# A change to a kernel

A Trainium2 kernel in raw Bass. Each change is traced through the code before it is run; then its result is given, and at the end why.

## The inputs

From the reference program:

~~~python
D_MODEL = 1024
BATCH = 1
SEQ = 512
DEPTH = 1
N_META = 16
BLOCK_Q = 128
EPS = 1e-6
NEG_INF = -1e30
SSM_WIDTH = D_MODEL // 2
SSM_GROUP = 16
SSM_GROUPS = SSM_WIDTH // SSM_GROUP
SSM_STATE = 64
DT_MIN = 1e-3
DT_MAX = 1e-1
ATT_HEADS = 4
QK_DIM = 64
V_DIM = 2 * QK_DIM
ATT_WIDTH = ATT_HEADS * V_DIM
QK_COLS = ATT_HEADS * 2 * QK_DIM
IN_COLS = SSM_WIDTH + 2 * QK_COLS + ATT_WIDTH + 2 * D_MODEL
SPLITS = (SSM_WIDTH,
          SSM_WIDTH + QK_COLS,
          SSM_WIDTH + 2 * QK_COLS,
          SSM_WIDTH + 2 * QK_COLS + ATT_WIDTH,
          SSM_WIDTH + 2 * QK_COLS + ATT_WIDTH + D_MODEL)
D_FF = ((8 * D_MODEL // 3 + 127) // 128) * 128
CONV_W = 3
DEPTH_2 = 2
GLA_HEADS = 4
GLA_DK = D_MODEL // 2 // GLA_HEADS
GLA_DV = D_MODEL // GLA_HEADS
GLA_GATE_RANK = 16
GLA_TAU = 16.0
GLA_CHUNK = 64
NSA_HEADS = 16
NSA_GROUPS = 4
NSA_HPG = NSA_HEADS // NSA_GROUPS
NSA_HEAD_DIM = D_MODEL // NSA_HEADS
CMP_BLOCK = 32
CMP_STRIDE = 16
CMP_HIDDEN = 256
SLC_BLOCK = 64
def setup_inputs(seed=0):
    out = dict(first_inputs(seed))
    for name, value in second_inputs(seed + 1).items():
        if name != "x":
            out[name + "_2"] = value
    return out
def setup_inputs(seed=0):
    import zlib
    import numpy as np
    out = dict(_drawn_inputs(seed))
    spreads = {}
    factors = {'ssm_a_re': 200.0,
     'ssm_glu_b': 8.0,
     'conv_b': 3.193,
     'gla_norm_g_2': 3.464,
     'nsa_cmp_pe_2': 3.792,
     'ssm_a_im': 10.739,
     'ssm_log_dt': 2.73,
     'ssm_b_re': 11.721,
     'ssm_b_im': 19.061,
     'ssm_c_re': 11.363,
     'ssm_c_im': 14.065}
    for name, (base, spread) in spreads.items():
        noise = np.random.default_rng([zlib.crc32(name.encode()), seed]).standard_normal(out[name].shape)
        drawn = base * np.exp(spread * noise) if base else spread * noise
        out[name] = __import__('jax').numpy.asarray(drawn.astype(out[name].dtype))
    for name, factor in factors.items():
        out[name] = (out[name] * factor).astype(out[name].dtype)
    return out
~~~

## The kernel

This version passes the check below. Parts that the changes do not touch are left out, as marked.

~~~python
from contextlib import ExitStack, contextmanager
import math
import numpy as np
import concourse.bass as bass
from concourse import mybir
F32 = mybir.dt.float32
I32 = mybir.dt.int32
U32 = mybir.dt.uint32
ALU = mybir.AluOpType
ACT = mybir.ActivationFunctionType
AX = mybir.AxisListType
P = 128
D = 1024
KD = D // P
SEQ = 512
META = 16
T1 = SEQ + META
HALF = T1 // 2
TT = SEQ // P
EPS = 1e-6
LN_EPS = 1e-5
# ... lines 22 to 29 left out
GH = 4
NH = 16
NG = 4
NCMP = 31
# ... lines 34 to 39 stand in the diff
    eye = np.eye(P, dtype=np.float32)
    c["ident"] = eye
    half = np.zeros((P, P), np.float32)
    half[:64, :64] = half[64:, 64:] = 1 / 64
    c["mean64"] = half
# ... lines 45 to 71 left out
    s["cos"], s["sin"] = rope(np.arange(SEQ))
    s["coscmp"], s["sincmp"] = rope(end)
    swap = np.zeros((P, P), np.float32)
    for b in (0, 64):
        for k in range(8):
# ... lines 77 to 86 stand in the diff
        for n in names:
            w = d[n].shape[1]
            out[n] = (at, at + w)
            at += w
# ... lines 91 to 98 left out
        ins.then_inc(self.sem, 1)
        self.eng.wait_ge(self.sem, self.n)
class Weights:
    def __init__(self, ring, landed, used):
# ... lines 103 to 108 stand in the diff
        self.total[n % RING] += 16 * len(parts)
        self.target.append(self.total[n % RING])
        return n
    def slot(self, n):
        return self.ring[:, n % RING, :]
    def retire(self, n, ins):
        ins.then_inc(self.used, 1)
        self.n_used += 1
        self.free[n] = (self.used, self.n_used)
    def retired_by(self, n, sem, value):
        self.free[n] = (sem, value)
# ... lines 120 to 129 stand in the diff
def slab_view(k, w):
    return lambda s: s[:, 0:k * w].rearrange("p (k w) -> p k w", k=k)
def tile_of(v, r=P):
    return v[0:r]
TILES1 = [(P, t, META + P * t) for t in range(TT)] + [(META, TT, 0)]
TILES2 = [(P, t, P * t) for t in range(TT)]
HALVES = ((0, HALF), (HALF, T1))
class Program:
    def __init__(self, nc, A, places1, places2, root):
        self.nc, self.A, self.p1, self.p2, self.root, self.stage_sems = nc, A, places1, places2, root, []
        self.ps = root.enter_context(nc.psum_tensor("ps", [P, 8, 512], F32))
# ... lines 141 to 150 stand in the diff
            yield ctx
    def recycle_semaphores(self):
        self.nc.clear_and_free_semaphores(self.stage_sems)
        self.stage_sems = []
        self.nc.all_engine_barrier()
    def sem(self, name):
        s = self.nc.alloc_semaphore(name=name)
        self.stage_sems.append(s)
        return s
    def sems(self, tag, *names):
        return [self.sem(f"{tag}_{x}") for x in names]
    def sb(self, ctx, name, shape, dt=F32):
        return ctx.enter_context(self.nc.sbuf_tensor(name, shape, dt))
    def const(self, which, name):
        a, b = (self.p1 if which == 1 else self.p2)[name]
        return self.A[f"const{which}"][:, a:b]
    def fm_slabs(self, w, c0, n, width=256):
        k = w.shape[0] // P
        return [self.W.add((slab_view(k, width), w[:, c0 + i * width:c0 + (i + 1) * width]
                            .rearrange("(k p) w -> p k w", p=P))) for i in range(n)]
    def tm_slabs(self, w, c0=0):
        return [self.W.add((slab_view(2, D), w[i * 256:(i + 1) * 256, c0:c0 + D]
                            .rearrange("(k p) w -> p k w", p=P))) for i in range(w.shape[0] // 256)]
    def cmp_slabs(self, w):
        return [self.W.add(*[(lambda s, h=h: s[64 * h:64 * h + 64, :].rearrange("p (k w) -> p k w", k=8),
# ... lines 176 to 191 stand in the diff
        self.n_glu = self.fm_slabs(A["ssm_glu_w"][0], 0, 1, 512)
        self.n_so, self.n_ao = [], []
        for i in range(2):
            self.n_so += self.fm_slabs(A["w_ssm_out"][0], i * 512, 1, 512)
            self.n_ao += self.fm_slabs(A["w_att_out"][0], i * 512, 1, 512)
# ... lines 197 to 208 left out
        self.n_moe = [self.moe_slabs(0)]
# ... lines 210 to 217 left out
    def fm_product(self, slab, kt, w, col, rhs, spans, done, m=P):
        v = slab_view(kt, w)(self.W.slot(slab))
        for bank, a, b in spans:
            for k in range(kt):
                ins = self.nc.tensor.matmul(self.ps[0:m, bank, 0:b - a], v[:, k, col:col + m], rhs(k, a, b),
                                            start=(k == 0), stop=(k == kt - 1))
        ins.then_inc(done, 1)
        return ins
    def tm_product(self, pe, slabs, lhsT, done, before=0, bank_free=None):
        n = 2 * len(slabs)
        for i, s in enumerate(slabs):
            self.W.arrived(pe, s)
            v = slab_view(2, D)(self.W.slot(s))
            for kk in range(2):
                k = 2 * i + kk
                for t in range(TT):
# ... lines 234 to 239 left out
                    if k == n - 1:
                        ins.then_inc(done, 1)
# ... lines 242 to 245 left out
    def norm_stage(self, tag, tiles, src, dst, dstT, kind, gam, bet, eps, loads=(), to_dram=None):
        nc, ps, W = self.nc, self.ps, self.W
        with self.new_stage() as ctx:
# ... lines 249 to 253 left out
            loaded, epsset, centred, rs, normed, turned, evac, dve_own, act_own = self.sems(
# ... lines 255 to 257 left out
            def _(act):
# ... lines 259 to 274 left out
                for i, (r, t, c0) in enumerate(tiles):
                    for hf in range(2):
                        act.wait_ge(turned, 2 * i + hf + 1)
                        v = ps[:, (2 * i + hf) % 8, :].rearrange("p (k c) -> p k c", k=4)[:, :, 0:r]
                        nc.scalar.copy(dstT[:, 4 * hf:4 * hf + 4, c0:c0 + r], v).then_inc(evac, 1)
# ... lines 280 to 324 left out
            def _(sp):
                W.send(sp)
                if to_dram is not None:
                    for i, (r, t, c0) in enumerate(tiles):
                        sp.wait_ge(normed, i + 1)
                        sp.dma_start(to_dram[t * P:(t + 1) * P, :], dst[:, t, :]).then_inc(self.out_stored, 16)
                    sp.wait_ge(self.out_stored, 16 * n)
    def s5_prepare(self, m, first_loads):
        nc, ps, W, A = self.nc, self.ps, self.W, self.A
        with self.new_stage() as ctx:
            ident = self.ident
# ... lines 336 to 343 left out
            loaded, par, padded, turned, sin_in, sin_out, own = self.sems(
# ... lines 345 to 362 left out
            def _(act):
                for to, frm in loads:
                    act.dma_start(to, frm).then_inc(loaded, 16)
                act.wait_ge(sin_in, 1)
                nc.scalar.activation(v["sn"], v["r"], ACT.Sin).then_inc(sin_out, 1)
                nc.scalar.activation(v["sh"], v["r"], ACT.Sin, scale=0.5).then_inc(sin_out, 1)
                for i in range(4):
                    act.wait_ge(turned, i + 1)
                    nc.scalar.copy(m["s5m"][:, i, :, :], ps[:, i, :].rearrange("p (t c) -> p t c", t=4))
            @block.vector
            def _(dve):
# ... lines 374 to 379 left out
                def reduce_by(x, parts):
                    src = x
                    for c in parts:
                        link(V.scalar_tensor_tensor(v["r"], v["kf"], -c, src, ALU.mult, ALU.add))
                        src = v["r"]
# ... lines 385 to 444 left out
            def _(pe):
                pe.wait_ge(loaded, 16 * (len(loads) + len(first_loads)))
                pe.wait_ge(padded, 1)
                for i in range(4):
                    for t in range(4):
                        src = bpad[:, i, 4 * t:4 * t + 4].rearrange("p j g c -> p (j g c)") if i < 2 else \
                            cpad[:, i - 2, t].rearrange("p g c -> p (g c)")
                        ins = nc.tensor.transpose(ps[:, i, t * P:(t + 1) * P], src, ident[:])
                    ins.then_inc(turned, 1)
            @block.sync
            def _(sp):
                for to, frm in first_loads:
                    sp.dma_start(to, frm).then_inc(loaded, 16)
                sp.wait_ge(loaded, 16 * (len(loads) + len(first_loads)))
                W.send(sp)
    def project_and_s5(self, m):
        nc, ps, W = self.nc, self.ps, self.W
# ... lines 462 to 565 left out
            def _(sp):
                W.send(sp)
    def qk_norm_stage(self, m):
        nc, ps, W, A = self.nc, self.ps, self.W, self.A
# ... lines 570 to 656 left out
            def _(sp):
                W.send(sp)
    def diff_attention(self, m):
        nc, ps, W = self.nc, self.ps, self.W
        units = [(hd, i) for hd in range(H1) for i in range(TT + 1)]
# ... lines 662 to 772 left out
            def _(sp):
                W.send(sp)
    def mix_stage(self, m):
        nc, ps, W, A = self.nc, self.ps, self.W, self.A
# ... lines 777 to 906 left out
            def _(sp):
                W.send(sp)
    def ffn_stage(self, hT, gT):
        nc, ps, W, A, h = self.nc, self.ps, self.W, self.A, self.h
# ... lines 911 to 985 left out
            def _(sp):
                W.send(sp)
    def first_block(self, stop=None):
        A, sb = self.A, self.sb
        with ExitStack() as ctx:
            m = {"hT": sb(ctx, "hT", [P, KD, T1]), "s5m": sb(ctx, "s5m", [P, 4, 4, P]),
                 "pw": sb(ctx, "pw", [P, 3, PAIRS, SC]), "dcol": sb(ctx, "dcol", [P, 4])}
            with ExitStack() as mid:
                m["qkvT"] = sb(mid, "qkvT", [P, 16, T1])
                m["gateT"] = sb(mid, "gateT", [P, 16, T1])
# ... lines 996 to 1021 left out
    def gla_project(self, m):
        nc, ps, W, A = self.nc, self.ps, self.W, self.A
        with self.new_stage() as ctx:
            sb = self.sb
            xT, qd, kn, kt = m["xT"], m["qd"], m["kn"], m["kt"]
# ... lines 1027 to 1031 left out
            X, mn, e = (sb(ctx, n, [P, GH, SEQ]) for n in ("gl_x", "gl_mn", "gl_e"))
# ... lines 1033 to 1093 left out
            def _(dve):
# ... lines 1095 to 1103 left out
                for hd in range(GH):
# ... lines 1105 to 1110 left out
                    V.tensor_tensor(mn[:, hd].rearrange("p (n t) -> p n t", t=64), c3,
                                    c3[:, :, 63:64].broadcast_to([P, 8, 64]), ALU.subtract).then_inc(dd_done, 1)
                dve.wait_ge(qk_out, 8)
                for hd in range(GH):
                    dve.wait_ge(eb_done, 2 * hd + 2)
                    V.tensor_copy(m["dec"][:, hd, :], e[:, hd].rearrange("p (n t) -> p n t", t=64)[:, :, 63]).then_inc(own, 1)
                    V.scalar_tensor_tensor(qd[:, hd], qd[:, hd], float(P) ** -0.5, e[:, hd], ALU.mult, ALU.mult).then_inc(own, 1)
# ... lines 1118 to 1123 left out
            def _(sp):
                W.send(sp)
    def gla_chunks(self, m):
        nc, ps, W = self.nc, self.ps, self.W
        with self.new_stage() as ctx:
# ... lines 1129 to 1134 left out
            loaded, zeroed, kt_done, kt_out, s_done, s_out, kv_done, st_done, o_done, o_out = self.sems(
                "gc", "loaded", "zeroed", "kt_done", "kt_out", "s_done", "s_out", "kv_done", "st_done", "o_done", "o_out")
            units = [(n, hd) for n in range(8) for hd in range(GH)]
            N = len(units)
            block = ctx.enter_context(nc.Block())
            def rows(n):
                return slice(64 * (n % 2), 64 * (n % 2) + 64)
            @block.tensor
            def _(pe):
# ... lines 1144 to 1148 left out
                for it in range(N + 2):
                    if it < N:
                        n, hd = units[it]
                        c = slice(64 * n, 64 * n + 64)
                        if it >= 2:
                            pe.wait_ge(s_out, it - 1)
# ... lines 1155 to 1162 left out
                    if u >= 0:
                        n, hd = units[u]
                        pe.wait_ge(s_out, u + 1)
# ... lines 1166 to 1176 left out
            def _(act):
                act.dma_start(mask[:], self.const(2, "glamask")).then_inc(loaded, 16)
                for t in range(TT):
                    act.wait_ge(kt_done, t + 1)
                    nc.scalar.copy(ktok[:, t, :], ps[:, t, :]).then_inc(kt_out, 1)
                for t in range(TT):
                    for hd in range(GH):
                        act.wait_ge(o_done, GH * (2 * t + 1) + hd + 1)
                        nc.scalar.copy(o[:, t, 256 * hd:256 * hd + 256], ps[:, 2 + hd, 0:256])\
                            .then_inc(o_out, 1)
            @block.vector
            def _(dve):
                V = nc.vector
                V.memset(S[:], 0.0).then_inc(zeroed, 1)
                dve.wait_ge(zeroed, 1)
                dve.wait_ge(loaded, 16)
                for it in range(N):
# ... lines 1194 to 1197 left out
                    V.copy_predicated(S[rows(n), it % 4, :], mask[rows(n), :].bitcast(U32), ps[rows(n), it % 2, 0:64])\
                        .then_inc(s_out, 1)
# ... lines 1200 to 1210 left out
            def _(sp):
                W.send(sp)
    def gla_out(self, m):
        nc, ps, W, A, h = self.nc, self.ps, self.W, self.A, self.h
        with self.new_stage() as ctx:
# ... lines 1216 to 1221 left out
            loaded, start, rs, o_ready, turned, t_out, y_done, y_out, own, actown = self.sems(
# ... lines 1223 to 1225 left out
            def _(pe):
                for t in range(TT):
                    pe.wait_ge(o_ready, t + 1)
                    for k in range(KD):
                        ins = nc.tensor.transpose(ps[:, 2 * t + k // 4, (k % 4) * P:(k % 4) * P + P], o[:, t, k * P:(k + 1) * P],
                                                  self.ident[:])
                    ins.then_inc(turned, 1)
                pe.wait_ge(t_out, TT)
                self.tm_product(pe, self.n_go, lambda k, t: oT[:, k, P * t:P * (t + 1)], y_done)
            @block.scalar
            def _(act):
                act.dma_start(gn[:], A["gla_norm_g_2"][0].partition_broadcast(P)).then_inc(loaded, 16)
# ... lines 1238 to 1245 left out
                for t in range(TT):
                    act.wait_ge(turned, t + 1)
                    nc.scalar.copy(oT[:, :, P * t:P * (t + 1)],
                                   ps[:, 2 * t:2 * t + 2, :].rearrange("p b (k c) -> p (b k) c", k=4)).then_inc(t_out, 1)
            @block.vector
            def _(dve):
                link = Chain(dve, own)
                V = nc.vector
                V.memset(eps[:], LN_EPS).then_inc(start, 1)
# ... lines 1255 to 1261 left out
                for t in range(TT):
                    dve.wait_ge(y_done, t + 1)
                    x = h[:, t, :].rearrange("p (a c) -> p a c", a=2)
                    V.scalar_tensor_tensor(x, x, ALPHA, ps[:, 2 * t:2 * t + 2, :], ALU.mult, ALU.add).then_inc(y_out, 1)
# ... lines 1266 to 1272 stand in the diff
            wr = sb(ctx, tag + "_wr", [P, KD, NE])
# ... lines 1274 to 1291 stand in the diff
                pe.wait_ge(loaded, 16 * len(loads))
                for t in range(TT):
                    for k in range(KD):
# ... lines 1295 to 1343 stand in the diff
                V = nc.vector
                def rank(dst, x, n, below):
                    link(V.memset(beats[:, :, 0:n, :], 0.0))
                    for c in range(4):
                        for a, b, op in ((0, c, ALU.is_gt), (c + 1, 4, ALU.is_ge)):
                            if a < b:
                                link(V.tensor_tensor(beats[:, c, 0:n, a:b], x[:, :, c:c + 1].broadcast_to([P, n, b - a]),
                                                     x[:, :, a:b], op))
                    for c in range(1, 4):
# ... lines 1353 to 1359 stand in the diff
                rank(by4(sel), by4(biased), 16, 2.0)
# ... lines 1361 to 1404 stand in the diff
                m = {"xT": xT, "qd": sb(gl, "qd", [P, GH, SEQ]), "kn": sb(gl, "kn", [P, GH, SEQ]),
                     "kt": sb(gl, "kt", [P, GH, SEQ]), "v": sb(gl, "gv", [P, TT, D]), "r": sb(gl, "gr", [P, TT, D]),
                     "dec": sb(gl, "dec", [P, GH, 8])}
                self.gla_project(m)
                m["o"] = sb(gl, "go", [P, TT, D])
                self.gla_chunks(m)
# ... lines 1411 to 1421 stand in the diff
            self.norm_stage("l1", TILES2, h, h, xT, "ln", g, b, LN_EPS, loads=ln_loads(0, 1))
            self.nsa(xT)
            if stop == "nsa":
# ... lines 1425 to 1431 stand in the diff
        with ExitStack() as ctx:
            m = {"xT": xT, "qT": sb(ctx, "nqT", [P, KD, SEQ]), "kd": sb(ctx, "nkd", [P, 2, NG, SEQ]),
                 "vsw": sb(ctx, "nvsw", [P, TT, 512]), "gates": sb(ctx, "ngates", [P, TT, 48]),
# ... lines 1435 to 1441 left out
    def nsa_project(self, m):
        nc, ps, W, A = self.nc, self.ps, self.W, self.A
        with self.new_stage() as ctx:
            sb = self.sb
            xT, kd = m["xT"], m["kd"]
            raw = sb(ctx, "np_raw", [P, 2, SEQ])
            t2 = sb(ctx, "np_t2", [P, 2, SEQ])
# ... lines 1449 to 1452 left out
            loaded, pr_done, raw_out, sw_done, rope_done, kc_out, v_done, v_out, g_done, g_out, dup, own, cosd = self.sems(
# ... lines 1454 to 1466 left out
            def _(pe):
# ... lines 1468 to 1510 left out
                ins.then_inc(g_done, 1)
                W.retired_by(self.n_gate, g_done, 1)
            @block.scalar
            def _(act):
                for to, frm in loads:
                    act.dma_start(to, frm).then_inc(loaded, 16)
                for it, (kind, n, i, what) in enumerate(tiles):
                    if kind == "rope":
# ... lines 1519 to 1523 left out
                        nc.scalar.copy(raw[:, r % 2], ps[:, it % 4, :]).then_inc(raw_out, 1)
                for t in range(TT):
                    act.wait_ge(v_done, t + 1)
                    nc.scalar.copy(m["vsw"][:, t, :], ps[:, (6 + t) % 8, :]).then_inc(v_out, 1)
                act.wait_ge(g_done, 1)
# ... lines 1529 to 1531 left out
            def _(dve):
# ... lines 1533 to 1536 left out
                for it, (kind, n, i, what) in enumerate(tiles):
                    if kind == "flat":
                        dve.wait_ge(pr_done, it + 1)
                        src = ps[:, it % 4, :].rearrange("p (n t) -> p n t", t=16)
# ... lines 1541 to 1554 left out
                    V.scalar_tensor_tensor(t2[:, 0], raw[:, s], scale, cos[:], ALU.mult, ALU.mult).then_inc(cosd, 1)
# ... lines 1556 to 1558 left out
                    if what[0] == "q":
                        V.tensor_tensor(m["qT"][:, what[1], :], t2[:, 0], t2[:, 1], ALU.add).then_inc(rope_done, 1)
# ... lines 1561 to 1573 left out
            def _(sp):
                W.send(sp)
                for j in range(2):
                    for i in range(2):
                        sp.wait_ge(rope_done, 8 + 2 * j + i + 1)
                        for g in range(2):
                            a, b = slice(64 * g, 64 * g + 64), slice(64 - 64 * g, 128 - 64 * g)
                            sp.dma_start(kd[b, j, 2 * i + g, :], kd[a, j, 2 * i + g, :]).then_inc(dup, 16)
                sp.wait_ge(dup, 16 * 8)
    def nsa_compress(self, m):
        nc, ps, W, A = self.nc, self.ps, self.W, self.A
        with self.new_stage() as ctx:
# ... lines 1586 to 1591 left out
            t1 = sb(ctx, "cm_t1", [P, 2 * C2])
            cs = sb(ctx, "cm_cs", [P, 2 * NCMP])
            swap = sb(ctx, "cm_swap", [P, P])
            loaded, h_done, h_out, k_done, k_out, sw_done, v_done, v_out, own = self.sems(
# ... lines 1596 to 1604 left out
            def _(pe):
                for kv in range(2):
                    for q in range(4):
# ... lines 1608 to 1610 left out
                        for p8 in range(8):
                            pos = 8 * q + p8
                            half, p16 = divmod(pos, 16)
# ... lines 1614 to 1640 left out
            def _(act):
                for to, frm in loads:
                    act.dma_start(to, frm).then_inc(loaded, 16)
                for kv in range(2):
                    act.wait_ge(h_done, kv + 1)
                    nc.scalar.activation(h1[:, kv].rearrange("p k a c -> p (k a) c"), ps[:, 4 * kv:4 * kv + 4, 0:C2], ACT.Silu)\
                        .then_inc(h_out, 1)
                act.wait_ge(k_done, 1)
                nc.scalar.copy(raw[:], ps[:, 0, 0:2 * C2]).then_inc(k_out, 1)
                act.wait_ge(v_done, 1)
                nc.scalar.copy(m["vc"][:].rearrange("p g d -> p (g d)"), ps[0:NCMP, 1, 0:256]).then_inc(v_out, 1)
            @block.vector
            def _(dve):
# ... lines 1654 to 1657 left out
                def by4(x):
                    return x.rearrange("p (g n) -> p g n", g=4)
# ... lines 1660 to 1667 left out
            def _(sp):
                W.send(sp)
    def nsa_attention(self, m):
        nc, ps, W = self.nc, self.ps, self.W
        with self.new_stage() as ctx:
# ... lines 1673 to 1681 left out
            loaded, s_done, c_read, maxed, exped, w_done, t_done, t_out, o_done, o_out, own = self.sems(
# ... lines 1683 to 1685 left out
            units = [(hd, i) for hd in range(NH) for i in range(TT)]
# ... lines 1687 to 1790 left out
            def _(sp):
                W.send(sp)
    def nsa_out(self, m):
        nc, ps, W, h = self.nc, self.ps, self.W, self.h
# ... lines 1795 to 1798 left out
            def _(pe):
                self.tm_product(pe, self.n_no, lambda k, t: m["xT"][:, k, P * t:P * (t + 1)], y_done)
            @block.vector
            def _(dve):
                for t in range(TT):
                    dve.wait_ge(y_done, t + 1)
                    x = h[:, t, :].rearrange("p (a c) -> p a c", a=2)
                    nc.vector.scalar_tensor_tensor(x, x, ALPHA, ps[:, 2 * t:2 * t + 2, :], ALU.mult, ALU.add).then_inc(y_out, 1)
            @block.sync
            def _(sp):
                W.send(sp)
def build(nc, A, out, places1, places2, stop=None):
# ... lines 1811 to 1819 left out
                def _(sp):
                    for n in range(K.W.sent - RING, K.W.sent):
                        K.W.arrived(sp, n)
# ... lines 1823 to 1830 left out
    arrays, A = {}, {}
# ... lines 1832 to 1836 left out
        A[name] = nc.dram_tensor(f"in_{name}", a.shape, _mybir.dt.from_np(a.dtype), kind="ExternalInput").ap()
# ... lines 1838 to 1841 left out
~~~

## The check

Each version is built for the chip and then run in the instruction-level simulator with its race detector on. The run must end, and the outputs must be finite and agree with the reference within bounds. A version can fail by a data race, a semaphore race, a deadlock, NaN or inf, wrong values, a read of memory that it has not written, or a refusal by the build. The simulator fills memory that was never written with NaN and refuses most reads of bytes that still belong to an earlier tile.

## Change 1, to the kernel above

~~~diff
--- before.py
+++ after.py
@@ -34,6 +34,9 @@
 NE = 16
 ALPHA = 4 ** 0.25
 EG = 4
+NGRP = NE // EG
+NB = SEQ // P + NGRP - 1
+XROW = D + EG
 RING = 6
 def constants():
     c = {}
@@ -77,10 +80,8 @@
             swap[b + k + 8, b + k] = 1
             swap[b + k, b + 8 + k] = 1
     s["swap"] = swap
-    pick = np.zeros((P, NE, P), np.float32)
-    for e in range(NE):
-        pick[e, e] = 1
-    s["pick"] = pick.reshape(P, -1)
+    s["before"] = (np.arange(P)[:, None] < np.arange(P)[None]).astype(np.float32)
+    s["block"] = np.broadcast_to(np.arange(NB, dtype=np.float32), (P, NB))
     c2 = np.concatenate(list(s.values()), 1)
     def places(d, names):
         at, out = 0, {}
@@ -103,6 +104,7 @@
         self.ring, self.landed, self.used = ring, landed, used
         self.parts, self.target, self.total = [], [], [0] * RING
         self.sent, self.n_used, self.free = 0, 0, {}
+        self.held = None
     def add(self, *parts):
         n = len(self.parts)
         self.parts.append(parts)
@@ -120,10 +122,12 @@
     def send(self, sp):
         while self.sent < len(self.parts) and (self.sent < RING or self.sent - RING in self.free):
             n = self.sent
+            if n == self.held:
+                break
             if n >= RING:
                 sp.wait_ge(*self.free[n - RING])
             for view, src in self.parts[n]:
-                sp.dma_start(view(self.slot(n)), src).then_inc(self.landed[n % RING], 16)
+                sp.dma_start(view(self.slot(n)), src() if callable(src) else src).then_inc(self.landed[n % RING], 16)
             self.sent += 1
     def arrived(self, pe, n):
         pe.wait_ge(self.landed[n % RING], self.target[n])
@@ -141,10 +145,14 @@
         self.ring = self.sb(root, "ring", [P, RING, 2048])
         self.ident = self.sb(root, "ident", [P, P])
         self.h = self.sb(root, "h", [P, TT + 1, D])
+        self.x_slots = nc.dram_tensor("x_slots", (NB * P, XROW), F32).ap()
+        self.y_slots = nc.dram_tensor("y_slots", (NB * P, D), F32).ap()
         self.W = Weights(self.ring, self.sems("slab_landed", *range(RING)), self.sem("slab_used"))
         self.out_stored = self.sem("out_stored")
         self.stage_sems = []
+        self.group = [None] * NB
         self.weight_order()
+        self.W.held = self.n_moe[0][0][0]
     @contextmanager
     def new_stage(self):
         with ExitStack() as ctx:
@@ -176,16 +184,22 @@
                               w[i * 512:(i + 1) * 512, :].rearrange("(k p) w -> p k w", p=64)) for h in range(2)])
                 for i in range(4)]
     def moe_slabs(self, l):
-        groups = []
-        for g in range(NE // EG):
-            gu, dn = [], []
-            for e in range(g * EG, g * EG + EG):
-                gu.append((self.fm_slabs(self.A["moe_w_gate_2"][l, e], 0, 1)[0],
-                           self.fm_slabs(self.A["moe_w_up_2"][l, e], 0, 1)[0]))
-            for e in range(g * EG, g * EG + EG):
-                dn += self.tm_slabs(self.A["moe_w_down_2"][l, e])
-            groups.append((gu, dn))
-        return groups
+        units = []
+        for blk in range(NB):
+            for e in range(EG):
+                def expert(name, blk=blk, e=e):
+                    return self.A[name][l][bass.ds(self.group[blk] * EG + e, 1)]
+                slabs = []
+                for half in range(2):
+                    slabs.append(self.W.add(*[
+                        (lambda s, j=j: s.rearrange("p (k w) -> p k w", k=4)[:, :, 256 * j:256 * j + 256],
+                         lambda name=name, half=half, expert=expert: expert(name)[:, 512 * half:512 * half + 512, :]
+                         .rearrange("o (k p) w -> p (o k) w", p=P))
+                        for j, name in enumerate(("moe_w_gate_2", "moe_w_up_2"))]))
+                slabs.append(self.W.add((slab_view(2, D), lambda expert=expert: expert("moe_w_down_2")
+                                         .rearrange("o (k p) w -> p (o k) w", p=P))))
+                units.append(slabs)
+        return units
     def weight_order(self):
         A = self.A
         self.n_in = self.fm_slabs(A["w_in"][0], 0, 16)
@@ -1266,7 +1280,7 @@
             @block.sync
             def _(sp):
                 W.send(sp)
-    def moe_stage(self, tag, groups, xT, pick):
+    def moe_stage(self, tag, units, next_held, xT, first):
         nc, ps, W, A, h = self.nc, self.ps, self.W, self.A, self.h
         with self.new_stage() as ctx:
             sb = self.sb
@@ -1274,18 +1288,32 @@
             br = sb(ctx, tag + "_br", [P, NE])
             s, biased, sel, w, gate = (sb(ctx, f"{tag}_{n}", [P, TT * NE]) for n in ("s", "biased", "sel", "w", "gate"))
             beats = sb(ctx, tag + "_beats", [P, 4, 16, 4])
-            gs = sb(ctx, tag + "_gs", [P, 16])
-            gsel = sb(ctx, tag + "_gsel", [P, 16])
+            gs, gsel, place = (sb(ctx, f"{tag}_{n}", [P, 16]) for n in ("gs", "gsel", "place"))
             ws = sb(ctx, tag + "_ws", [P, 2, TT])
-            gateT = sb(ctx, tag + "_gateT", [NE, SEQ])
-            sg, t1 = (sb(ctx, f"{tag}_{n}", [P, 2, SEQ]) for n in ("sg", "t1"))
-            hT = sb(ctx, tag + "_hT", [P, 2 * EG, SEQ])
-            loaded, lg_done, s_out, gate_done, gt_done, gt_out, gu_done, b_done, sg_out, h_done, y_done, y_out, own = self.sems(
-                tag, "loaded", "lg_done", "s_out", "gate_done", "gt_done", "gt_out", "gu_done", "b_done", "sg_out",
-                "h_done", "y_done", "y_out", "own")
+            before, ones = sb(ctx, tag + "_before", [P, P]), sb(ctx, tag + "_ones", [P, P])
+            count, nblk, first_blk = (sb(ctx, f"{tag}_{n}", [P, NGRP]) for n in ("count", "nblk", "first_blk"))
+            blockno, gidf = sb(ctx, tag + "_blockno", [P, NB]), sb(ctx, tag + "_gidf", [P, NB])
+            gid = sb(ctx, tag + "_gid", [P, NB], I32)
+            slotf = sb(ctx, tag + "_slotf", [P, TT])
+            slot = sb(ctx, tag + "_slot", [P, TT], U32)
+            rows = sb(ctx, tag + "_rows", [P, TT, XROW])
+            xb = sb(ctx, tag + "_xb", [P, 2, XROW])
+            gw = sb(ctx, tag + "_gw", [P, 2, EG])
+            xbT = sb(ctx, tag + "_xbT", [P, 2, KD, P])
+            sg = sb(ctx, tag + "_sg", [P, 2, 256])
+            hb = sb(ctx, tag + "_hb", [P, 2, 256])
+            hT = sb(ctx, tag + "_hT", [P, 2, 2, P])
+            yb = sb(ctx, tag + "_yb", [P, 2, D])
+            yg = sb(ctx, tag + "_yg", [P, TT, D])
+            (loaded, zeroed, ones_set, rows_in, lg_done, s_out, g_done, cum_done, gid_done, slot_done, sent, x_in, xt_done, xt_out,
+             gu_done, sg_out, h_done, t_done, t_out, d_done, y_out, y_stored, y_in, h_out, own) = self.sems(
+                tag, "loaded", "zeroed", "ones_set", "rows_in", "lg_done", "s_out", "g_done", "cum_done", "gid_done", "slot_done",
+                "sent", "x_in", "xt_done", "xt_out", "gu_done", "sg_out", "h_done", "t_done", "t_out", "d_done",
+                "y_out", "y_stored", "y_in", "h_out", "own")
             loads = [(wr[:], A["moe_w_router_2"].rearrange("(k p) e -> p k e", p=P)),
-                     (br[:], A["moe_b_router_2"].partition_broadcast(P))]
-            NGR = len(groups)
+                     (br[:], A["moe_b_router_2"].partition_broadcast(P)),
+                     (before[:], self.const(2, "before")), (blockno[:], self.const(2, "block"))]
+            NU = len(units)
             block = ctx.enter_context(nc.Block())
             @block.tensor
             def _(pe):
@@ -1295,49 +1323,134 @@
                         ins = nc.tensor.matmul(ps[:, 0, NE * t:NE * (t + 1)], xT[:, k, P * t:P * (t + 1)], wr[:, k, :],
                                                start=(k == 0), stop=(k == KD - 1))
                 ins.then_inc(lg_done, 1)
-                pe.wait_ge(gate_done, 1)
-                for t in range(TT):
-                    ins = nc.tensor.transpose(ps[0:NE, 7, P * t:P * (t + 1)], gate[:, NE * t:NE * (t + 1)], self.ident[:])
-                ins.then_inc(gt_done, 1)
-                for g, (gu, dn) in enumerate(groups):
-                    for e, slabs in enumerate(gu):
-                        ee = g * EG + e
-                        for i in range(2):
-                            y = 2 * ee + i
-                            if e == 0 and g:
-                                pe.wait_ge(y_out, TT * (g - 1) + i + 1)
-                            if y >= 2:
-                                pe.wait_ge(h_done, y - 1)
-                            else:
-                                pe.wait_ge(s_out, 1)
-                            b = 2 * (y % 2)
-                            for j, n in enumerate(slabs):
-                                W.arrived(pe, n)
-                                self.fm_product(n, KD, 256, i * P, lambda k, a, c: xT[:, k, a:c], [(b + j, 0, SEQ)], gu_done)
-                                if i == 1:
-                                    W.retired_by(n, gu_done, 2 * y + j + 1)
-                            if i == 0:
-                                if e == 0 and g:
-                                    pe.wait_ge(y_out, TT * (g - 1) + 3)
-                                if ee == 0:
-                                    pe.wait_ge(gt_out, 1)
-                                nc.tensor.matmul(ps[:, 4 + ee % 2, :], pick[:, ee, :], gateT[:], start=True, stop=True)\
-                                    .then_inc(b_done, 1)
-                    pe.wait_ge(h_done, 2 * EG * (g + 1))
-                    if g:
-                        pe.wait_ge(y_out, TT * g)
-                    self.tm_product(pe, dn, lambda k, t: hT[:, k, P * t:P * (t + 1)], y_done, before=TT * g)
+                pe.wait_ge(g_done, 1)
+                pe.wait_ge(ones_set, 1)
+                for t in range(TT):
+                    nc.tensor.matmul(ps[:, 1, 4 * t:4 * t + 4], before[:], gsel[:, 4 * t:4 * t + 4], start=True, stop=(t == 0))
+                    for t2 in range(t):
+                        nc.tensor.matmul(ps[:, 1, 4 * t:4 * t + 4], ones[:], gsel[:, 4 * t2:4 * t2 + 4], start=False,
+                                         stop=(t2 == t - 1))
+                for t in range(TT):
+                    ins = nc.tensor.matmul(ps[:, 1, 16:20], ones[:], gsel[:, 4 * t:4 * t + 4], start=(t == 0), stop=(t == TT - 1))
+                ins.then_inc(cum_done, 1)
+                def turn_x(blk, q):
+                    if q == 0:
+                        pe.wait_ge(x_in, 16 * (blk + 1))
+                    if 2 * blk + q:
+                        pe.wait_ge(xt_out, 2 * blk + q)
+                    for k in range(4):
+                        ins = nc.tensor.transpose(ps[:, 7, P * k:P * (k + 1)], xb[:, blk % 2, P * (4 * q + k):P * (4 * q + k + 1)],
+                                                  self.ident[:])
+                    ins.then_inc(xt_done, 1)
+                turn_x(0, 0)
+                turn_x(0, 1)
+                for it in range(NU + 2):
+                    if it < NU:
+                        blk, e = divmod(it, EG)
+                        if e == 0:
+                            pe.wait_ge(xt_out, 2 * blk + 2)
+                        if it >= 2:
+                            pe.wait_ge(h_done, it - 1)
+                        elif it == 1:
+                            pe.wait_ge(slot_done, 1)
+                        for half in range(2):
+                            n = units[it][half]
+                            W.arrived(pe, n)
+                            v = slab_view(4, 512)(W.slot(n))
+                            for k in range(4):
+                                ins = nc.tensor.matmul(ps[:, it % 2, :], xbT[:, blk % 2, 4 * half + k, :], v[:, k, :],
+                                                       start=(half == 0 and k == 0), stop=(half == 1 and k == 3))
+                            if half == 0:
+                                W.retire(n, ins)
+                        ins.then_inc(gu_done, 1)
+                        W.retired_by(n, gu_done, it + 1)
+                        if e in (1, 2) and blk + 1 < NB:
+                            turn_x(blk + 1, e - 1)
+                    u = it - 1
+                    if 0 <= u < NU:
+                        pe.wait_ge(h_done, u + 1)
+                        if u:
+                            pe.wait_ge(t_out, u)
+                        for k in range(2):
+                            ins = nc.tensor.transpose(ps[:, 2, P * k:P * (k + 1)], hb[:, u % 2, P * k:P * (k + 1)], self.ident[:])
+                        ins.then_inc(t_done, 1)
+                    u = it - 2
+                    if u >= 0:
+                        blk, e = divmod(u, EG)
+                        n = units[u][2]
+                        W.arrived(pe, n)
+                        pe.wait_ge(t_out, u + 1)
+                        if e == 0 and blk >= 2:
+                            pe.wait_ge(y_out, blk - 1)
+                        v = slab_view(2, D)(W.slot(n))
+                        for k in range(2):
+                            for hf in range(2):
+                                ins = nc.tensor.matmul(ps[:, 3 + 2 * (blk % 2) + hf, :], hT[:, u % 2, k, :],
+                                                       v[:, k, 512 * hf:512 * hf + 512], start=(e == 0 and k == 0),
+                                                       stop=(e == EG - 1 and k == 1))
+                        ins.then_inc(d_done, 1)
+                        W.retired_by(n, d_done, u + 1)
             @block.scalar
             def _(act):
                 for to, frm in loads:
                     act.dma_start(to, frm).then_inc(loaded, 16)
+                for t in range(TT):
+                    nc.scalar.copy(rows[:, t, 0:D], h[:, t, :]).then_inc(rows_in, 1)
                 act.wait_ge(lg_done, 1)
                 nc.scalar.activation(s[:], ps[:, 0, 0:TT * NE], ACT.Sigmoid).then_inc(s_out, 1)
-                for y in range(2 * NE):
-                    act.wait_ge(gu_done, 2 * y + 1)
-                    if y >= 2:
-                        act.wait_ge(h_done, y - 1)
-                    nc.scalar.activation(sg[:, y % 2], ps[:, 2 * (y % 2), :], ACT.Silu).then_inc(sg_out, 1)
+                def load_x(blk):
+                    if blk >= 2:
+                        act.wait_ge(xt_done, 2 * (blk - 1))
+                        act.wait_ge(h_done, EG * (blk - 1))
+                    act.dma_start(xb[:, blk % 2, :], self.x_slots[P * blk:P * (blk + 1), :]).then_inc(x_in, 16)
+                def copy_x(blk, q):
+                    act.wait_ge(xt_done, 2 * blk + q + 1)
+                    nc.scalar.copy(xbT[:, blk % 2, 4 * q:4 * q + 4, :].rearrange("p k c -> p (k c)"), ps[:, 7, :])\
+                        .then_inc(xt_out, 1)
+                act.wait_ge(sent, 16 * (TT + (NB if first else 0)))
+                load_x(0)
+                load_x(1)
+                copy_x(0, 0)
+                copy_x(0, 1)
+                for it in range(NU + 1):
+                    if it < NU:
+                        blk, e = divmod(it, EG)
+                        act.wait_ge(gu_done, it + 1)
+                        if it >= 2:
+                            act.wait_ge(h_done, it - 1)
+                        nc.scalar.activation(sg[:, it % 2], ps[:, it % 2, 0:256], ACT.Silu).then_inc(sg_out, 1)
+                        if e in (1, 2) and blk + 1 < NB:
+                            copy_x(blk + 1, e - 1)
+                    u = it - 1
+                    if u >= 0:
+                        act.wait_ge(t_done, u + 1)
+                        if u >= 2:
+                            act.wait_ge(d_done, u - 1)
+                        nc.scalar.copy(hT[:, u % 2].rearrange("p k c -> p (k c)"), ps[:, 2, 0:256]).then_inc(t_out, 1)
+                        if u % EG == EG - 1 and u // EG + 2 < NB:
+                            load_x(u // EG + 2)
+            @block.gpsimd
+            def _(pool):
+                if first:
+                    nc.gpsimd.memset(yg[:, 0:2, :], 0.0).then_inc(zeroed, 1)
+                    pool.wait_ge(zeroed, 1)
+                    z = yg[:, 0:2, :].rearrange("p a c -> p (a c)")[:, 0:XROW]
+                    for blk in range(NB):
+                        pool.dma_start(self.x_slots[P * blk:P * (blk + 1), :], z).then_inc(sent, 16)
+                base = 16 * NB if first else 0
+                if first:
+                    pool.wait_ge(sent, base)
+                pool.wait_ge(slot_done, 1)
+                for t in range(TT):
+                    nc.gpsimd.indirect_dma_start(self.x_slots, bass.IndirectOffsetOnAxis(slot[:, t:t + 1], 0),
+                                                 rows[:, t, :], None).then_inc(sent, 16)
+                for blk in range(NB):
+                    pool.wait_ge(y_out, blk + 1)
+                    pool.dma_start(self.y_slots[P * blk:P * (blk + 1), :], yb[:, blk % 2, :]).then_inc(y_stored, 16)
+                pool.wait_ge(y_stored, 16 * NB)
+                for t in range(TT):
+                    nc.gpsimd.indirect_dma_start(yg[:, t, :], None, self.y_slots,
+                                                 bass.IndirectOffsetOnAxis(slot[:, t:t + 1], 0)).then_inc(y_in, 16)
             @block.vector
             def _(dve):
                 link = Chain(dve, own)
@@ -1353,7 +1466,8 @@
                         link(V.tensor_tensor(beats[:, 0, 0:n, :], beats[:, 0, 0:n, :], beats[:, c, 0:n, :], ALU.add))
                     link(V.tensor_scalar(dst, beats[:, 0, 0:n, :], below, None, ALU.is_lt))
                 def by4(x, n=16):
-                    return x[:].rearrange("p (a b) -> p a b", a=n)
+                    return x[:, :].rearrange("p (a b) -> p a b", a=n)
+                V.memset(ones[:], 1.0).then_inc(ones_set, 1)
                 dve.wait_ge(loaded, 16 * len(loads))
                 dve.wait_ge(s_out, 1)
                 link(V.tensor_tensor(by4(biased, TT), by4(s, TT), br[:].unsqueeze(1).broadcast_to([P, TT, NE]), ALU.add))
@@ -1361,44 +1475,71 @@
                 link(V.tensor_tensor(w[:], sel[:], biased[:], ALU.mult))
                 link(V.reduce_sum(gs[:], by4(w), AX.X))
                 rank(by4(gsel, 4), by4(gs, 4), 4, 1.0)
+                link(V.tensor_copy(place[:], gsel[:]))
+                link(V.tensor_copy(gs[:], gsel[:]))
+                V.tensor_copy(count[:, 0:1], gsel[:, 0:1]).then_inc(g_done, 1)
+                dve.wait_ge(g_done, 1)
                 link(V.tensor_tensor(w[:], sel[:], s[:], ALU.mult))
-                link(V.tensor_tensor(by4(w), by4(w), gsel[:].unsqueeze(2).broadcast_to([P, 16, 4]), ALU.mult))
+                link(V.tensor_tensor(by4(w), by4(w), gs[:].unsqueeze(2).broadcast_to([P, 16, 4]), ALU.mult))
                 link(V.reduce_sum(ws[:, 0], by4(w, TT), AX.X))
                 link(V.reciprocal(ws[:, 1], ws[:, 0]))
-                V.tensor_tensor(by4(gate, TT), by4(w, TT), ws[:, 1].unsqueeze(2).broadcast_to([P, TT, NE]), ALU.mult)\
-                    .then_inc(gate_done, 1)
-                dve.wait_ge(gt_done, 1)
-                V.tensor_copy(gateT[:], ps[0:NE, 7, :]).then_inc(gt_out, 1)
-                for y in range(2 * NE):
-                    g, u = divmod(y, 2 * EG)
-                    dve.wait_ge(sg_out, y + 1)
-                    dve.wait_ge(gu_done, 2 * y + 2)
-                    dve.wait_ge(b_done, y // 2 + 1)
-                    if y:
-                        dve.wait_ge(h_done, y)
-                    link(V.tensor_tensor(t1[:, y % 2], sg[:, y % 2], ps[:, 2 * (y % 2) + 1, :], ALU.mult))
-                    V.tensor_tensor(hT[:, u, :], t1[:, y % 2], ps[:, 4 + (y // 2) % 2, :], ALU.mult).then_inc(h_done, 1)
-                    if u == 2 * EG - 1:
-                        for t in range(TT):
-                            dve.wait_ge(y_done, TT * g + t + 1)
-                            if g:
-                                dve.wait_ge(y_out, TT * (g - 1) + t + 1)
-                            x = h[:, t, :].rearrange("p (a c) -> p a c", a=2)
-                            V.scalar_tensor_tensor(x, x, ALPHA if g == 0 else 1.0, ps[:, 2 * t:2 * t + 2, :],
-                                                   ALU.mult, ALU.add).then_inc(y_out, 1)
+                link(V.tensor_tensor(by4(gate, TT), by4(w, TT), ws[:, 1].unsqueeze(2).broadcast_to([P, TT, NE]), ALU.mult))
+                link(V.reduce_sum(rows[:, :, D:XROW], gate[:].rearrange("p (t g e) -> p t e g", t=TT, g=NGRP), AX.X))
+                dve.wait_ge(cum_done, 1)
+                link(V.tensor_copy(count[:], ps[:, 1, 16:20]))
+                link(V.tensor_scalar(nblk[:], count[:], 0.0, None, ALU.is_gt))
+                for k in range(1, SEQ // P):
+                    link(V.scalar_tensor_tensor(nblk[:], count[:], float(P * k), nblk[:], ALU.is_gt, ALU.add))
+                link(V.memset(first_blk[:], 0.0))
+                for g in range(1, NGRP):
+                    link(V.tensor_tensor(first_blk[:, g:g + 1], first_blk[:, g - 1:g], nblk[:, g - 1:g], ALU.add))
+                link(V.tensor_scalar(gidf[:], blockno[:], first_blk[:, 1:2], None, ALU.is_ge))
+                for g in range(2, NGRP):
+                    link(V.scalar_tensor_tensor(gidf[:], blockno[:], first_blk[:, g:g + 1], gidf[:], ALU.is_ge, ALU.add))
+                V.tensor_copy(gid[:], gidf[:]).then_inc(gid_done, 1)
+                link(V.tensor_scalar(first_blk[:], first_blk[:], float(P), None, ALU.mult))
+                link(V.tensor_tensor(by4(gs, TT), by4(ps[:, 1, 0:16], TT), first_blk[:].unsqueeze(1).broadcast_to([P, TT, NGRP]),
+                                     ALU.add))
+                link(V.tensor_tensor(gs[:], gs[:], place[:], ALU.mult))
+                link(V.reduce_sum(slotf[:], by4(gs, TT), AX.X))
+                dve.wait_ge(rows_in, TT)
+                V.tensor_copy(slot[:], slotf[:]).then_inc(slot_done, 1)
+                for it in range(NU):
+                    blk, e = divmod(it, EG)
+                    dve.wait_ge(sg_out, it + 1)
+                    if e == 0:
+                        dve.wait_ge(x_in, 16 * (blk + 1))
+                        link(V.tensor_copy(gw[:, blk % 2, :], xb[:, blk % 2, D:XROW]))
+                    if it >= 2:
+                        dve.wait_ge(t_done, it - 1)
+                    V.scalar_tensor_tensor(hb[:, it % 2], sg[:, it % 2], gw[:, blk % 2, e:e + 1], ps[:, it % 2, 256:512],
+                                           ALU.mult, ALU.mult).then_inc(h_done, 1)
+                    u = it - 3
+                    for u in ([it - 3] if it < NU - 1 else [it - 3, it - 2, it - 1, it]):
+                        if u >= 0 and u % EG == EG - 1:
+                            blk = u // EG
+                            dve.wait_ge(d_done, u + 1)
+                            if blk >= 2:
+                                dve.wait_ge(y_stored, 16 * (blk - 1))
+                            V.tensor_copy(yb[:, blk % 2, :].rearrange("p (a c) -> p a c", a=2),
+                                          ps[:, 3 + 2 * (blk % 2):5 + 2 * (blk % 2), :]).then_inc(y_out, 1)
+                for t in range(TT):
+                    dve.wait_ge(y_in, 16 * TT)
+                    V.scalar_tensor_tensor(h[:, t, :], h[:, t, :], ALPHA, yg[:, t, :], ALU.mult, ALU.add).then_inc(h_out, 1)
             @block.sync
             def _(sp):
+                sp.wait_ge(gid_done, 1)
+                self.group = [sp.value_load(gid[0:1, b:b + 1], min_val=0, max_val=NGRP - 1) for b in range(NB)]
+                W.held = next_held
                 W.send(sp)
     def second_block(self, out, stop=None):
         A, sb = self.A, self.sb
         with ExitStack() as ctx:
             xT = sb(ctx, "xT", [P, KD, SEQ])
-            pick = sb(ctx, "pick", [NE, NE, P])
             g, b = sb(ctx, "ln_g", [P, D]), sb(ctx, "ln_b", [P, D])
             h = self.h
             def ln_loads(i, j):
                 return [(g[:], A["ln_g_2"][i, j].partition_broadcast(P)), (b[:], A["ln_b_2"][i, j].partition_broadcast(P))]
-            pa, pb = self.p2["pick"]
             self.recycle_semaphores()
             self.norm_stage("x0", TILES2, h, None, xT, None, None, None, 0.0)
             with ExitStack() as gl:
@@ -1411,11 +1552,10 @@
                 self.gla_out(m)
             if stop == "gla":
                 return
-            pick_load = [(pick[:], A["const2"][0:NE, pa:pb].rearrange("p (e c) -> p e c", e=NE))]
-            self.norm_stage("l0", TILES2, h, h, xT, "ln", g, b, LN_EPS, loads=ln_loads(0, 0) + pick_load)
+            self.norm_stage("l0", TILES2, h, h, xT, "ln", g, b, LN_EPS, loads=ln_loads(0, 0))
             if stop == "ln0":
                 return
-            self.moe_stage("m0", self.n_moe[0], xT, pick)
+            self.moe_stage("m0", self.n_moe[0], self.n_moe[1][0][0], xT, True)
             if stop == "moe0":
                 return
             self.recycle_semaphores()
@@ -1425,7 +1565,7 @@
                 return
             self.recycle_semaphores()
             self.norm_stage("l2", TILES2, h, h, xT, "ln", g, b, LN_EPS, loads=ln_loads(1, 0))
-            self.moe_stage("m1", self.n_moe[1], xT, pick)
+            self.moe_stage("m1", self.n_moe[1], None, xT, False)
             self.norm_stage("l3", TILES2, h, h, None, "ln", g, b, LN_EPS, loads=ln_loads(1, 1), to_dram=out[0])
     def nsa(self, xT):
         A, sb, h = self.A, self.sb, self.h
~~~

### Trace

1. The hunks in order.
   - Constants: NGRP=4, NB=7, XROW=1028. `pick` gives way to `before` [P,P] and `block` [P,7].
   - Weights: `held` stops `send`, and sources may be callables.
   - Program: DRAM `x_slots` (896,1028) and `y_slots` (896,1024), plus `self.group`.
   - `moe_slabs`: 28 units of three slabs each, with the expert chosen by a register.
   - `moe_stage`: new tiles, 25 semaphores, and new PE, ACT, Pool, DVE and SP programs using banks 0 to 7.
   - `second_block`: `pick` is removed and the held indices are passed in.

2. Can `held` stall the weights? Earlier stages stop at `n_moe[0][0][0]`. In m0, SP waits for `gid_done`, loads seven registers, and sets the next held index before `send`. The lambdas bind `blk=blk, e=e` and read `self.group` at send time, after it is filled. With RING=6, slab 3it+1 needs slab 3(it-2)+1, released by `gu_done` it-1. Slab 3it needs `retire` of unit it-2. Down slab 3(it-1)+2 needs down it-3, whose matmuls are issued in PE iteration it-1. All of these precede their need, so the ring advances. The router needs no new slab.

3. Shapes. A gate part is 512 rows by 256 columns into a [P,4,256] window, and up takes the next 256 columns. Two parts give a target step of 32. Down is [P,2,1024] = 2048 columns. These match `slab_view(4, 512)` and `slab_view(2, D)`. Each matmul writes at most 512 fp32, which is one bank.

4. Slot arithmetic. `rank(..., 1.0)` leaves one group per token. `before` counts earlier tokens in a tile and `ones` adds earlier tiles, so positions are unique within a group. Blocks needed are at most 4+3=7. `gidf` sums three comparisons, so it lies in 0..3. The bank 1 groups run one after another on disjoint columns. Each `start` clears bits and keeps data, as the Trainium skill's PSUM page says, and no open group is cut. `gsel` is complete before `g_done`, and `ones_set` guards `ones`.

5. Who writes `rows` and the slots? ACT writes columns 0:1024 and DVE writes 1024:1028. DVE waits `rows_in` 4 before `slot_done`, so both parts are ready for Pool. Pool zeroes all seven `x_slots` blocks from 1028 columns of `yg`, waits `sent` 112, then scatters four times. ACT waits `sent` 16*(4+7)=176, the full total. In m1 the unfilled rows keep finite values from m0, and the wait is 64, also the total. Every read byte has been written.

6. PSUM banks. At it=0 bank 0 is overwritten after `xt_out` 2, which ACT produces after the sigmoid. At it=1 `slot_done` protects bank 1, the last DVE reader being the `gs` sum. Later trips wait `h_done` it-1, which follows both ACT's read and DVE's read of that bank; DVE waits `sg_out` first, so the two readers do not overlap. Bank 7 alternates through `xt_done`/`xt_out`. Bank 2 is guarded by `t_out`. Banks 3,4 and 5,6 wait `y_out` blk-1.

7. Is there a cycle? At it=6 DVE evacuates u=3 on `d_done` 4. PE issues that in iteration 5, which needs `h_done` 5, already given. At u=8 PE iteration 10 needs `y_out` 1, from DVE trip 6. In the last trip, it=27, DVE has already given `h_done` 28 before waiting `d_done` 28, which PE reaches in iteration 29. No cycle appears.

8. `x_in` next. ACT runs `load_x(0)` then `load_x(1)`. For blk 0 and 1 the `if blk >= 2` waits are skipped, so two DMAs, into `xb[:, 0]` and `xb[:, 1]`, are in flight together, each `.then_inc(x_in, 16)`. PE in `turn_x(0, 0)` does `pe.wait_ge(x_in, 16 * (blk + 1))`, which is 16.
   Does something make that 16 mean block 0 alone? The DMA page of the Trainium skill says completion is not FIFO per issuing engine. It adds that two DMAs in flight on one semaphore can fill each other's count, since up to 16 engines increment independently. Nothing on ACT stands between the two loads. `copy_x(0, 0)` comes after both are issued, and PE's first wait needs no earlier fact. So 16 can be made of increments from both loads while part of `xb[:, 0]` is missing. The wait by DVE at it=0 for its `gw` copy has the same value.

9. Do later loads repeat it? `load_x(2)` waits `h_done` 4. PE has by then passed `x_in` 32 in its iteration 1, so both first loads have landed. Load 3 follows `xt_done` 4, after PE's wait for 48. Only the first pair is exposed.

10. `y_stored` has the same form. Pool issues store 0 after `y_out` 1 and store 1 after `y_out` 2, with no wait on `y_stored` between them. DVE before block 2 waits `y_stored` 16*(2-1)=16 and then overwrites `yb[:, 0]`. Store 0 may still lack an increment while store 1 supplies one. Compute time separates them in practice, but no wait orders them. The `y_in` wait is for all 64, and Pool's own `y_stored` wait is for all 112, so those are complete counts.

11. Visible contrast. `Weights` keeps one landed semaphore per ring slot, and the printed DMA waits for `dup`, `out_stored` and the s5 loads ask for full totals. The new partial waits are therefore a new form.

12. Space. Persistent ring, ident, h, xT and LN tiles take about 95 KB, and the new stage about 70 KB, far below the limit. Pool touches only SBUF and DRAM.

13. Ranking. The `x_in` fault exists on every run, because both loads are issued before any wait for either. The `y_stored` fault comes later. The forecast is a semaphore race at the first `x_in` wait. The residual doubt is whether the detector treats same-queue DMA increments as ordered.

Verdict before the run: it fails with a semaphore race (chance of passing: 17 in 100).

### Result

The version failed with a semaphore race.

~~~text
SemaphoreRace: PE (I-7038) waits for semaphore $176 m0_x_in >= 16, which can be met by Activation (I-7724) (incremented it to 16) and also by Activation (I-7725) (incremented it to 32): on hardware the wait may pass after either.
~~~

## Trying a fix

Step 8 found this: the PE wait I-7038 for $176 `m0_x_in` >= 16 is the one in `turn_x(0, 0)`, and Activation's I-7724 and I-7725 are `load_x(0)` and `load_x(1)`. Step 10's `y_stored` is the same slip, mended too with one semaphore per buffer.

~~~diff
--- before.py
+++ after.py
@@ -1306,9 +1306,11 @@
             yb = sb(ctx, tag + "_yb", [P, 2, D])
             yg = sb(ctx, tag + "_yg", [P, TT, D])
-            (loaded, zeroed, ones_set, rows_in, lg_done, s_out, g_done, cum_done, gid_done, slot_done, sent, x_in, xt_done, xt_out,
-             gu_done, sg_out, h_done, t_done, t_out, d_done, y_out, y_stored, y_in, h_out, own) = self.sems(
+            x_in = self.sems(tag, "x_in0", "x_in1")
+            y_stored = self.sems(tag, "y_stored0", "y_stored1")
+            (loaded, zeroed, ones_set, rows_in, lg_done, s_out, g_done, cum_done, gid_done, slot_done, sent, xt_done, xt_out,
+             gu_done, sg_out, h_done, t_done, t_out, d_done, y_out, y_in, h_out, own) = self.sems(
                 tag, "loaded", "zeroed", "ones_set", "rows_in", "lg_done", "s_out", "g_done", "cum_done", "gid_done", "slot_done",
-                "sent", "x_in", "xt_done", "xt_out", "gu_done", "sg_out", "h_done", "t_done", "t_out", "d_done",
-                "y_out", "y_stored", "y_in", "h_out", "own")
+                "sent", "xt_done", "xt_out", "gu_done", "sg_out", "h_done", "t_done", "t_out", "d_done",
+                "y_out", "y_in", "h_out", "own")
             loads = [(wr[:], A["moe_w_router_2"].rearrange("(k p) e -> p k e", p=P)),
                      (br[:], A["moe_b_router_2"].partition_broadcast(P)),
@@ -1336,5 +1338,5 @@
                 def turn_x(blk, q):
                     if q == 0:
-                        pe.wait_ge(x_in, 16 * (blk + 1))
+                        pe.wait_ge(x_in[blk % 2], 16 * (blk // 2 + 1))
                     if 2 * blk + q:
                         pe.wait_ge(xt_out, 2 * blk + q)
@@ -1403,5 +1405,5 @@
                         act.wait_ge(xt_done, 2 * (blk - 1))
                         act.wait_ge(h_done, EG * (blk - 1))
-                    act.dma_start(xb[:, blk % 2, :], self.x_slots[P * blk:P * (blk + 1), :]).then_inc(x_in, 16)
+                    act.dma_start(xb[:, blk % 2, :], self.x_slots[P * blk:P * (blk + 1), :]).then_inc(x_in[blk % 2], 16)
                 def copy_x(blk, q):
                     act.wait_ge(xt_done, 2 * blk + q + 1)
@@ -1447,6 +1449,7 @@
                 for blk in range(NB):
                     pool.wait_ge(y_out, blk + 1)
-                    pool.dma_start(self.y_slots[P * blk:P * (blk + 1), :], yb[:, blk % 2, :]).then_inc(y_stored, 16)
-                pool.wait_ge(y_stored, 16 * NB)
+                    pool.dma_start(self.y_slots[P * blk:P * (blk + 1), :], yb[:, blk % 2, :]).then_inc(y_stored[blk % 2], 16)
+                pool.wait_ge(y_stored[0], 16 * ((NB + 1) // 2))
+                pool.wait_ge(y_stored[1], 16 * (NB // 2))
                 for t in range(TT):
                     nc.gpsimd.indirect_dma_start(yg[:, t, :], None, self.y_slots,
@@ -1509,5 +1512,5 @@
                     dve.wait_ge(sg_out, it + 1)
                     if e == 0:
-                        dve.wait_ge(x_in, 16 * (blk + 1))
+                        dve.wait_ge(x_in[blk % 2], 16 * (blk // 2 + 1))
                         link(V.tensor_copy(gw[:, blk % 2, :], xb[:, blk % 2, D:XROW]))
                     if it >= 2:
@@ -1521,5 +1524,5 @@
                             dve.wait_ge(d_done, u + 1)
                             if blk >= 2:
-                                dve.wait_ge(y_stored, 16 * (blk - 1))
+                                dve.wait_ge(y_stored[blk % 2], 16 * (blk // 2))
                             V.tensor_copy(yb[:, blk % 2, :].rearrange("p (a c) -> p a c", a=2),
                                           ps[:, 3 + 2 * (blk % 2):5 + 2 * (blk % 2), :]).then_inc(y_out, 1)
~~~

Load `blk + 2` follows `xt_done`, so PE has already waited for load `blk` on the same semaphore. Store `blk + 2` follows a `y_out` that DVE gives only after waiting for store `blk`. The totals are 64 and 48 for seven stores. Each stage takes two more semaphores, 27 in all, from about $176, below 256. The remaining risk is a hidden fault in the scatters, the gathers or the second expert stage; a pass is likelier than not. Chance of passing: 77 in 100.

The patched version stopped with an error in the simulator.

~~~text
RuntimeError: Attempt to wait on semaphore #131 cm_h_done but uncleared and last updated by m1_sent
~~~

### A second try, on top of the first

The first fault is gone; another that it hid now shows. `W.retired_by` stores a stage semaphore in `free`, and `send` waits on it only when it sends the slab six later. The change's `if n == self.held: break` stops SP before m1's first slab throughout the sparse-attention stages. The waits for the six slabs in front of it therefore move into m1, after `recycle_semaphores` has cleared and freed their semaphores. Number 131, once `cm_h_done`, is by then `m1_sent`, which the scatters raise. That a compress slab is retired by `cm_h_done` is likely: those lines are left out. One repair is to have SP make these waits while the semaphores still carry their meaning. At the hold in `send` this covers both expert stages and keeps program order on SP before the later loads.

~~~diff
--- before.py
+++ after.py
@@ -124,6 +124,10 @@
             n = self.sent
             if n == self.held:
+                for k in range(n - RING, n):
+                    if self.free.get(k) is not None:
+                        sp.wait_ge(*self.free[k])
+                        self.free[k] = None
                 break
-            if n >= RING:
+            if n >= RING and self.free[n - RING] is not None:
                 sp.wait_ge(*self.free[n - RING])
             for view, src in self.parts[n]:
~~~

Each retired slab in front of the hold is now waited for once, in a stage before the recycle, and its entry stays in `free` as None, so the loop condition still holds. Everything before the held slab has been sent, so PE can reach those retirements and no cycle should arise. The risk left is the `dup` copies behind `W.send`, or a hidden fault later in m1 or in the values. Chance of passing: 83 in 100.

The patched version passed the check.

The patched version passed, not run on a chip. Both faults are cured: each buffer has its own count, and SP makes the pending waits before the recycle. No run tested the `y_stored` split alone. The first try's "from about $176" is not the start of the stage's numbers: $176 was `x_in`, the twelfth name in its list. Prefetch and hold remain. The second try says "their semaphores" were cleared and freed, which is too wide: `slab_used`, through which `retire` frees slabs, is outside `stage_sems`. Its compress retirement was a guess at left-out lines, marked likely; the run fits it.

## Why change 1 failed

Two rules decide the case. The first is from the Trainium skill's DMA page: DMAs in flight on one semaphore can fill each other's count. Before the change `x_in` and `y_stored` did not exist, and `landed` had one semaphore per ring slot.

The second follows from `free`, which keeps a semaphore and a value: a wait on a stage semaphore, if it is made at all, has to come before `recycle_semaphores` gives its number away. Before the change `send` had no hold, so it sent on as soon as slots were retired, and these waits fell in the stage that retired the slab or soon after, ahead of the recycle.

A chip could be harmed by the first fault too: the DMA page reports stale partitions seen on trn2 with a shared semaphore. This kernel on a chip: not run.

The trace in hindsight. The forecast was right; step 8 decided it. Step 9 is false in "Load 3 follows `xt_done` 4, after PE's wait for 48": the wait for 48 opens `turn_x(2, 0)`, which gives `xt_done` 5. What orders load 3 is its wait for `h_done` 8, so the conclusion stands. Step 10's `y_stored` fault was real by the same rule, though no run reported it; the patched version splits it by parity. Step 2's "so the ring advances" did not test the first m1 slabs, held across `recycle_semaphores`, and that is where the second fault lay. The first result settles step 13's doubt: the checker did not take the same-queue increments of the two loads as ordered.

To carry over. When a change double-buffers DMA loads or stores on one counting semaphore, check for each partial wait whether a later DMA on it can be issued both before that wait has passed and before the increments that the wait counts have all arrived. An order after either one is enough. Check the unguarded first pair first. When a change postpones a send, check that the waits stored for it still come before their semaphores are recycled.
